# A change to a kernel

A Trainium2 kernel in raw Bass. Each change is traced through the code before it is run; then its result is given, and at the end why.

## The inputs

From the reference program:

~~~python
D_MODEL = 2048
BATCH = 1
SEQ = 256
DEPTH = 1
DEC_BATCH = 8
DEC_SEQ = 4
PAST_LEN = 1024
PAGE_SIZE = 128
HEAD_DIM = 128
A_GROUPS = ((128, 1), (512, 4), (2048, 16))
A_HPG = 2
A_HEADS = A_HPG * len(A_GROUPS)
A_QBLK = 128
B_HEADS = 4
B_BLOCK = 256
B_TOPK = 3
B_QBLK = 128
C_CHUNK = 128
C_GROUPS = 4
C_GROUP_DIM = 128
C_WIDTH = C_GROUPS * C_GROUP_DIM
D_WINDOWS = (2, 4, 8, 16)
D_GROUP_DIM = 128
D_WIDTH = len(D_WINDOWS) * D_GROUP_DIM
D_STATE = max(D_WINDOWS) - 1
D_FF = 5632
CONV_W = 3
REL_BUCKETS = 32
REL_MAX_EXACT = 16
REL_MAX_DIST = 2048
N_BIAS_HEADS = A_HEADS + B_HEADS
N_BRANCH = 4
EPS = 1e-6
NEG = -1e30
A_W = A_HEADS * HEAD_DIM
A_OUT = A_HPG * HEAD_DIM
B_W = B_HEADS * HEAD_DIM
OFF_AQ = 0
OFF_AK = OFF_AQ + A_W
OFF_AV = OFF_AK + A_W
OFF_BQ = OFF_AV + A_W
OFF_BK = OFF_BQ + B_W
OFF_BV = OFF_BK + B_W
OFF_C = OFF_BV + B_W
OFF_D = OFF_C + 2 * C_WIDTH
OFF_G = OFF_D + D_WIDTH
N_IN = OFF_G + N_BRANCH * D_MODEL
~~~

The reference program's inputs, by name, type and shape:

~~~text
x_prompt: float32 [1, 256, 2048]
x_sample: float32 [8, 4, 2048]
cache_win0: float32 [1, 8, 128, 2, 2, 128]
cache_win1: float32 [1, 8, 512, 2, 2, 128]
cache_win2: float32 [1, 8, 1024, 2, 2, 128]
cache_k: float32 [1, 80, 128, 4, 128]
cache_v: float32 [1, 80, 128, 4, 128]
page_table: int32 [8, 8]
state_pool: float32 [1, 8, 15, 512]
state_conv: float32 [1, 8, 2, 11264]
rel_bias_table: float32 [32, 10]
norm_mix_pre: float32 [1, 2048]
w_in: float32 [1, 2048, 13568]
c_ln_g: float32 [1, 512]
c_ws: float32 [1, 4, 128, 128]
c_bs: float32 [1, 4, 128]
d_w: float32 [1, 4, 128, 128]
d_scale: float32 [1, 512]
p_a: float32 [1, 256, 2048]
p_b: float32 [1, 512, 2048]
p_c: float32 [1, 512, 2048]
p_d: float32 [1, 512, 2048]
w_o: float32 [1, 2048, 2048]
norm_mix_post: float32 [1, 2048]
norm_ffn_pre: float32 [1, 2048]
w_up: float32 [1, 2048, 11264]
conv_w: float32 [1, 3, 11264]
conv_b: float32 [1, 11264]
w_down: float32 [1, 5632, 2048]
norm_ffn_post: float32 [1, 2048]
~~~

## The kernel

This version passes the check below. Parts that the changes do not touch are left out, as marked.

~~~python
from contextlib import ExitStack
import numpy as np
import concourse.bass as bass
from concourse import mybir
F32 = mybir.dt.float32
F32R = mybir.dt.float32r
I32 = mybir.dt.int32
ALU = mybir.AluOpType
ACT = mybir.ActivationFunctionType
AX = mybir.AxisListType
P = 128
D_MODEL, KC = 2048, 16
NP_TOK, NB, NT = 256, 8, 4
NS = NB * NT
TOK = NP_TOK + NS
# ... lines 16 to 23 left out
D_FF = 5632
FC = D_FF // P
# ... lines 26 to 32 left out
N_O = 14
# ... lines 34 to 37 left out
N_GATE, N_PROJ, SLOTS = 64, 16, 7
U_PROJ = U_MIX + N_GATE
U_GATE = U_PROJ + N_PROJ
# ... lines 41 to 48 left out
        self.sem, self.known, self.key = sem, known, key
# ... lines 50 to 105 left out
def build(nc, known, d, o, ctx):
    def sem(name):
        return ctx.enter_context(nc.semaphore(name))
    base = (nc.sbuf_base + 63) // 32 * 32
    CH = TOK * 4
    R_XN = base
    R_Z = R_XN + 2 * KC * CH
    R_RAW = R_Z + 49152
    R_SPLIT = R_RAW + N_RAW * 8192
    R_M = R_SPLIT + 2 * N_SPLIT * 8192
    R_VTOK = R_M + N_O * CH
    R_U = R_VTOK + 2 * 1280 * 4 + 256
    R_SMALL = R_M + 2 * KC * CH
    assert R_U + 10240 <= R_SMALL
    def sb(name, shape, dt, at):
        return nc.alloc_sbuf_tensor_at(name, shape, dt, offset=at)
    small = [R_SMALL]
    def keep(name, shape, dt=F32):
        n = 4
        for s in shape[1:]:
            n *= s
        at = small[0]
        small[0] += (n + 31) // 32 * 32
        return sb(name, shape, dt, at)
    xn_hi = sb("xn_hi", [P, KC, TOK], F32R, R_XN)
    xn_lo = sb("xn_lo", [P, KC, TOK], F32R, R_XN + KC * CH)
    Z = sb("Z", [P, N_MIX, TOK], F32, R_Z)
    w_raw = [sb(f"w_raw{s}", [P, SEG, UNIT_COLS], F32, R_RAW + 8192 * s) for s in range(N_RAW)]
    w_hi = [sb(f"w_hi{s}", [P, SEG, UNIT_COLS], F32R, R_SPLIT + 8192 * s) for s in range(N_SPLIT)]
    w_lo = [sb(f"w_lo{s}", [P, SEG, UNIT_COLS], F32R, R_SPLIT + 8192 * (N_SPLIT + s)) for s in range(N_SPLIT)]
    x_nat = sb("x_nat", [P, 3, D_MODEL], F32, R_Z)
    xw = sb("xw", [P, KC, TOK], F32, R_Z + 3 * D_MODEL * 4)
    sq_a = sb("sq_a", [P, 4, SEG, TOK], F32, R_Z + 3 * D_MODEL * 4)
    oh_prompt = sb("oh_prompt", [33, 4, 384], F32, R_Z + 3 * D_MODEL * 4 + KC * CH)
    x_T = sb("x_T", [P, KC, TOK], F32, R_M)
    prow = sb("prow", [88, 4, P], F32, R_M + KC * CH)
    nrow = sb("nrow", [72, P], F32, R_M + KC * CH + 2048)
    tabx = sb("tabx", [33, N_HEADS, P], F32, R_M + KC * CH + 2560)
    urow = sb("urow", [P, 4, 384], F32, R_U)
    U = sb("U", [P, N_HEADS, 256], F32, R_U)
    xe_a = sb("xe_a", [P, 4, XE], F32, R_RAW)
    xe_b = sb("xe_b", [P, 4, XE], F32, R_RAW + 6784)
    pooled = sb("pooled", [P, 4, TOK], F32, R_RAW + 13568)
    vn = sb("vn", [P, 4, TOK], F32, R_RAW + 18176)
    vc_tok = sb("vc_tok", [P, 3, 512], F32, R_RAW + 22784)
    sq_c = sb("sq_c", [P, 4, TOK], F32, R_RAW + 13568)
    dw = sb("dw", [P, 4, P], F32, R_RAW + 28928)
    Lp = sb("Lp", [P, 2, 768], F32, R_SPLIT)
    PTp = sb("PTp", [P, 2, 768], F32, R_SPLIT + 6144)
    k_tok = sb("k_tok", [P, 3, 1280], F32, R_SPLIT + 12288)
    ws_nat = sb("ws_nat", [P, 4, P], F32, R_SPLIT + 27648)
    ws_T = sb("ws_T", [P, 4, P], F32, R_SPLIT + 29696)
    v_tok = sb("v_tok", [P, 2, 1280], F32, R_VTOK)
    O = sb("O", [P, N_O, TOK], F32, R_M)
    oh_sample = sb("oh_sample", [65, S_ALL], F32, R_RAW + 8192)
    oh_r = sb("oh_r", [65, OH_R], F32R, R_RAW + 8192 + (S_ALL * 4 + 31) // 32 * 32)
    k_half = sb("k_half", [P, 4, 512], F32, R_Z)
    w1 = sb("w1", [P, 4, 512], F32, R_Z + 8192)
    w0 = sb("w0", [P, 512], F32, R_Z + 16384)
    kt_2 = sb("kt_2", [P, HPG, 2, P], F32, R_Z + 18432)
    v_half = sb("v_half", [P, 4, 512], F32, R_Z + 20736)
    kt_1 = sb("kt_1", [P, HPG, 512], F32, R_Z + 28928)
    kt_0 = sb("kt_0", [P, HPG, P], F32, R_Z + 33024)
    bias_b = sb("bias_b", [P, PAST + NB * NS], F32, R_Z + 34560)
    bias_a = sb("bias_a", [P, 320 + NB * 96], F32, R_Z + 39680)
    sig = sb("sig", [P, 4, TOK], F32, R_Z + 44032)
    kt_b = sb("kt_b", [P, B_HEADS, 512], F32, R_VTOK)
    pt_b = sb("pt_b", [P, 9, B_HEADS, 32], F32, R_VTOK + 8192)
    qs_a = sb("qs_a", [P, 3, HPG, NT, 32], F32, R_VTOK + 12800)
    w2 = sb("w2", [P, 2, 512], F32, R_VTOK + 15872)
    sig_back = [sb(f"sig_back{s}", [P, 4, TOK], F32, R_XN + 4 * CH * s) for s in range(4)]
# ... lines 177 to 183 stand in the diff
    x1 = sb("x1", [P, KC, TOK], F32, R_Z + KC * CH)
    hist_c = sb("hist_c", [P, 2 * FC, 16], F32, R_Z + 2 * KC * CH)
    crow = sb("crow", [P, 11, P], F32, R_Z + 2 * KC * CH + 2 * FC * 64)
    sq_b = sb("sq_b", [P, 4, SEG, TOK], F32, R_XN)
    xw_b = sb("xw_b", [P, KC, TOK], F32, R_M)
    H = [sb(f"H{s}", [P, 4, HW], F32, R_M + 4896 * s) for s in range(2)]
    hc = [sb(f"hc{s}", [P, 4, HW], F32, R_M + 9792 + 4896 * s) for s in range(2)]
    act_hi = sb("act_hi", [P, 4, TOK], F32R, R_M + 19584)
    act_lo = sb("act_lo", [P, 4, TOK], F32R, R_M + 24192)
    tails = sb("tails", [P, 2 * FC, TAIL], F32, R_M + 28800)
    tail_rows = sb("tail_rows", [7 * TAIL, 13, P], F32, R_RAW)
    y_nat = sb("y_nat", [P, 3, D_MODEL], F32, R_XN)
    sq_f = sb("sq_f", [P, 4, SEG, TOK], F32, R_M)
    ident = keep("ident", [P, P])
    ones = keep("ones", [P, P])
    conv = keep("conv", [P, 4, 2 * FC])
    gains = keep("gains", [P, 72])
    stat = keep("stat", [P, 3, TOK])
    v_own = keep("v_own", [NS, 1280])
    z_own = keep("z_own", [P, 30, NS])
    tab = keep("tab", [33, N_HEADS])
    tab2 = keep("tab2", [65, N_HEADS])
    tab_a = keep("tab_a", [65, 3, 32])
    pages = keep("pages", [1, NB * NPG], I32)
    ramp = keep("ramp", [P, 64])
    spread = keep("spread", [NT, NS])
    same = keep("same", [NS, NB])
    rank = keep("rank", [P, 4])
    bs = keep("bs", [1, 4, P])
    bs_own = keep("bs_own", [1, 4, NB, NT])
    wd = keep("wd", [NS, 4, NB, NT])
    col = keep("col", [P, 16])
    qs_b = keep("qs_b", [P, B_HEADS, 32])
    R_X = small[0]
    tab_b = sb("tab_b", [65, NT, P], F32, R_X)
    tabr_b = sb("tabr_b", [65, NT, P], F32R, R_X + 2048)
    hist_rows = sb("hist_rows", [120, 512], F32, R_X + 4096)
    xd_rows = sb("xd_rows", [NS, 2, 512], F32, R_X + 6144)
    L_b = sb("L_b", [P, PAST + NS], F32, R_X)
    L_a = sb("L_a", [P, 416], F32, R_X + 4224)
    pt_a = sb("pt_a", [P, 4, NT, 32], F32, R_X + 5888)
    ob = sb("ob", [P, P], F32, R_X + 7936)
    oa = sb("oa", [P, 256], F32, R_X + 8448)
    v_own_a = sb("v_own_a", [96, 256], F32, R_X + 9472)
    small[0] += 10496
    if small[0] > nc.sbuf_usable_end:
        raise ValueError(f"SBUF: {small[0]} over {nc.sbuf_usable_end}")
    NORM = {"mix_pre": 0, "mix_post": 16, "ffn_pre": 32, "ffn_post": 48, "c_ln": 64, "d_scale": 68}
    ps = nc.alloc_psum_tensor("ps", [P, 8, 512], F32)
    u_dram = nc.dram_tensor("u_dram", [N_HEADS, P, 384], F32)
    x_dram = nc.dram_tensor("x_dram", [P, KC, TOK], F32)
    sig_dram = nc.dram_tensor("sig_dram", [N_PROJ, P, 4 * TOK], F32)
    def view(t, n_part, off, dims):
        a = t[:]
        return bass.AP(a.tensor, a.offset + off, [[a.ap[0][0], n_part]] + dims)
    pe = Count(sem("pe_done"), known, "pe")
    act = Count(sem("act_done"), known, "act")
    dve = Count(sem("dve_done"), known, "dve")
    pool = Count(sem("pool_done"), known, "pool")
    landed = {k: sem(f"landed_{k}") for k in
              ["prow", "nrow", "tab", "tab2", "oh_prompt", "x", "u", "x_saved", "hist", "ws", "dw", "small", "pages",
               "oh_sample", "x_back", "crow"]}
    x_landed = [sem(f"x_landed{q}") for q in range(4)]
    u_stored = [sem(f"u_stored{s}") for s in range(4)]
    w_landed = [sem(f"w_landed{s}") for s in range(N_RAW)]
    k_landed, v_landed = sem("k_landed"), sem("v_landed")
    win_landed = [sem(f"win{g}_landed") for g in range(3)]
    sig_saved = sem("sig_saved")
    sig_landed = [sem(f"sig_landed{s}") for s in range(4)]
    stored = sem("stored")
    copied = sem("copied")
    n_stored = [0, 0]
    hi_ready, lo_ready, unit_done = sem("hi_ready"), sem("lo_ready"), sem("unit_done")
    keys_turned, scored = sem("keys_turned"), sem("scored")
    keys_even, keys_odd = sem("keys_even"), sem("keys_odd")
# ... lines 259 to 265 stand in the diff
    conv_step = sem("conv_step")
    gelu_done, act_f, act_hi_ready, act_ready = sem("gelu_done"), sem("act_f"), sem("act_hi_ready"), sem("act_ready")
    block = ctx.enter_context(nc.Block())
    def store(e, dst, src):
        n_stored[0] += 16
        e.dma_start(dst, src).then_inc(stored, 16)
    units = []
    for slot in range(HPG):
        for m in range(2):
            units.append(([(Q_A + 2 * g + slot, K_A + 2 * g + slot, 2 * g + slot, 2 * g + slot) for g in range(3)],
                          slot, m))
    for h in range(B_HEADS):
        for m in range(2):
            units.append(([(Q_B + h, K_B + h, A_HEADS + h, A_HEADS + h)], 2 + h, m))
    NU = len(units)
    NA = NU - 2 * B_HEADS
    def room(k):
        if k < NA:
            return 3 * (k % 2), 768 * (k % 2), k % 3, 6 * 512
        return (k - NA) % 6, 256 * (k % 3), k % 3, (6 + k % 2) * 512
    def ahead(k):
        return min(k + (2 if k >= NA - 1 else 1), NU - 1)
    def unit_no(u0, per, i, j):
        if isinstance(i, int):
            return u0 + per * i + j, (u0 + per * i + j) // N_RAW, j % N_RAW, j % N_SPLIT
        return i * per + (u0 + j), i * (per // N_RAW) + (u0 + j) // N_RAW, j % N_RAW, j % N_SPLIT
    def ffn_unit(i, j):
        if isinstance(i, int) and i == 0:
            return unit_no(U_FFN, 12, 0, j)
        return unit_no(U_FFN - 4, 12, i, j)
    @block.sync
    def _(sp):
        sp.dma_start(x_nat[0:NS, 2, :], d["x_sample"].rearrange("n t c -> (n t) c")).then_inc(landed["x"], 16)
        for q in range(4):
            cols = slice(512 * q, 512 * q + 512)
            sp.dma_start(x_nat[:, 0:2, cols], d["x_prompt"][0, :, cols].rearrange("(m p) c -> p m c", p=P))\
                .then_inc(x_landed[q], 16)
        for name, dst, src in (
                ("nrow", nrow[0:16, :], d["norm_mix_pre"][0].rearrange("(c p) -> c p", p=P)),
                ("nrow", nrow[16:32, :], d["norm_mix_post"][0].rearrange("(c p) -> c p", p=P)),
                ("nrow", nrow[32:48, :], d["norm_ffn_pre"][0].rearrange("(c p) -> c p", p=P)),
                ("nrow", nrow[48:64, :], d["norm_ffn_post"][0].rearrange("(c p) -> c p", p=P)),
                ("nrow", nrow[64:68, :], d["c_ln_g"][0].rearrange("(c p) -> c p", p=P)),
                ("nrow", nrow[68:72, :], d["d_scale"][0].rearrange("(c p) -> c p", p=P)),
                ("tab", tab[0:32, :], d["rel_bias_table"])):
            sp.dma_start(dst, src).then_inc(landed[name], 16)
        def load(no, src):
            u, _, slot, _ = no
            if not isinstance(u, int) or u >= N_RAW:
                need = u - (N_RAW - 1)
                if not isinstance(need, int):
                    need = sp.snap(sp.to_reg(need))
                    sp.wait_ge(landed["x"], 16)
                sp.wait_ge(lo_ready, need)
            sp.dma_start(w_raw[slot][:, 0:src.shape[1], 0:src.shape[2]], src).then_inc(w_landed[slot], 16)
        def rows(w, r0, k, c0, n=UNIT_COLS):
            return w[bass.ds(r0, k * P), bass.ds(c0, n)].rearrange("(k p) c -> p k c", p=P)
        w_in, w_up, w_down = d["w_in"][0], d["w_up"][0], d["w_down"][0]
        def mix_group(i, h, g):
            for j in range(4):
# ... lines 326 to 328 left out
        for name, dst, src in (
# ... lines 330 to 340 left out
            sp.dma_start(dst, src).then_inc(landed[name], 16)
# ... lines 342 to 346 left out
        sp.dma_start(U[:, :, :], bass.AP(u_dram.ap().tensor, P - 1, [[383, P], [P * 384, N_HEADS], [1, 256]]))\
            .then_inc(landed["u"], 16)
# ... lines 349 to 387 left out
        for row, dst, n in ((0, 0, 32), (0, 32, 32), (32, 64, 1)):
            sp.dma_start(oh_sample[dst:dst + n, :], d["c_sample"][row:row + n, :]).then_inc(landed["oh_sample"], 16)
        def page_loads(n, cache, half, dst, landed_at):
            for q in range(4):
                page = sp.value_load(pages[0:1, n * NPG + 4 * half + q:n * NPG + 4 * half + q + 1], min_val=0,
                                     max_val=cache.shape[0] - 1)
                sp.dma_start(dst[:, q:q + 1, :], cache[bass.ds(page, 1)].rearrange("a p h e -> p a (h e)"))\
# ... lines 395 to 417 left out
        def gate_load(v):
# ... lines 419 to 421 left out
            elif v < N_GATE + N_PROJ:
                i, b = (v - N_GATE) // 4, v % 4
                load(unit_no(U_MIX, 16, 0, v), rows(d["p_" + "abcd"[b]][0], 0, P_CHUNKS[b], i * UNIT_COLS))
        def sig_load(p):
            if p >= 4:
                sp.wait_ge(p_used, p - 3)
            sp.dma_start(sig_back[p % 4][:, :, :], sig_dram.ap()[p]).then_inc(sig_landed[p % 4], 16)
        sp.wait_ge(pe.sem, pe.at(("S", NA - 1)))
        sp.wait_ge(dve.sem, dve.at(("oc", 2)))
        sp.wait_ge(pool.sem, pool.at("z_own"))
        sp.wait_ge(landed["pages"], 16)
# ... lines 433 to 436 left out
        sp.wait_ge(dve.sem, dve.at(("P", NU - 1)))
# ... lines 438 to 460 left out
        sp.wait_ge(sig_saved, 16 * N_PROJ)
        for p in range(4):
            sig_load(p)
        for p in range(N_PROJ):
            gate_load(N_GATE + p + 4)
            if p + 4 < N_PROJ:
# ... lines 467 to 471 left out
        def up(i):
            for v in range(2):
                for j in range(4):
                    load(ffn_unit(i, 4 * v + j), rows(w_up, j * 512, SEG, i * UNIT_COLS + v * D_FF))
# ... lines 476 to 487 left out
        for c in range(7):
            nk = 13 if c < 2 * FC - 84 else 12
            r = c * TAIL
            for t, rows_out in ((0, o[8][0, 0]), (2, o[16][0].rearrange("n t c -> (n t) c"))):
                k = rows_out.shape[0]
                dst = bass.AP(rows_out.tensor, rows_out.offset + c * P, [[2 * D_FF, k], [7 * P, nk], [1, P]])
# ... lines 494 to 504 left out
    def _(e):
        e.memset(ident[:, :], 0.0).then_inc(pool.sem, pool.step("ident0"))
        e.memset(ones[:, :], 1.0).then_inc(pool.sem, pool.step("ones"))
        e.wait_ge(pool.sem, pool.at("ident0"))
        e.affine_select(out=ident[:, :], in_=ident[:, :], compare_op=ALU.not_equal, fill=1.0, base=0,
                        pattern=[[-1, P]], channel_multiplier=1).then_inc(pool.sem, pool.step("ident"))
        e.wait_ge(pool.sem, pool.at("ident"))
        e.memset(tab[32:33, :], NEG).then_inc(pool.sem, pool.step("tab_neg"))
        e.wait_ge(pool.sem, pool.at("tab_neg"))
        e.memset(tab2[64:65, :], NEG).then_inc(pool.sem, pool.step("tab2_neg"))
        e.wait_ge(pool.sem, pool.at("tab2_neg"))
        e.memset(tab_a[:, :, :], 0.0).then_inc(pool.sem, pool.step("tab_a0"))
        e.memset(tab_b[:, :, :], 0.0).then_inc(pool.sem, pool.step("tab_b0"))
        e.wait_ge(lo_ready, U_MIX)
        e.wait_ge(z_copied, 11)
        e.memset(xe_a[:, :, 0:HIST], 0.0).then_inc(pool.sem, pool.step("xe0"))
        e.tensor_copy(xe_a[:, :, HIST:XS], Z[:, X_D:N_MIX, 0:NP_TOK]).then_inc(pool.sem, pool.step("xe1"))
        for c in range(4):
            e.tensor_copy(view(xe_a, P, c * XE + XS + HIST, [[HIST + NT, NB], [1, NT]]),
                          view(Z, P, (X_D + c) * TOK + NP_TOK, [[NT, NB], [1, NT]]))\
                .then_inc(pool.sem, pool.step(("xe2", c)))
        e.wait_ge(pool.sem, pool.at(("xe2", 3)))
        e.wait_ge(dve.sem, dve.at("xe_hist"))
        e.tensor_tensor(xe_b[:, :, 1:XE], xe_a[:, :, 1:XE], xe_a[:, :, 0:XE - 1], ALU.add)\
            .then_inc(pool.sem, pool.step("s2"))
        e.wait_ge(pool.sem, pool.at("s2"))
        e.tensor_tensor(xe_a[:, 1:4, 3:XE], xe_b[:, 1:4, 3:XE], xe_b[:, 1:4, 1:XE - 2], ALU.add)\
            .then_inc(pool.sem, pool.step("s4"))
        e.wait_ge(pool.sem, pool.at("s4"))
        e.tensor_tensor(xe_b[:, 2:4, 7:XE], xe_a[:, 2:4, 7:XE], xe_a[:, 2:4, 3:XE - 4], ALU.add)\
            .then_inc(pool.sem, pool.step("s8"))
        e.wait_ge(pool.sem, pool.at("s8"))
        e.tensor_tensor(xe_a[:, 3, 15:XE], xe_b[:, 3, 15:XE], xe_b[:, 3, 7:XE - 8], ALU.add)\
            .then_inc(pool.sem, pool.step("s16"))
        e.wait_ge(act.sem, act.at("ws_T"))
        e.affine_select(out=ws_T[:, :, :], in_=ws_T[:, :, :], compare_op=ALU.is_ge, fill=0.0, base=0,
                        pattern=[[0, 4], [1, P]], channel_multiplier=-1).then_inc(pool.sem, pool.step("ws_T"))
        e.tensor_copy(z_own[:, Q_A:V_A, :], Z[:, Q_A:V_A, NP_TOK:TOK]).then_inc(pool.sem, pool.step("z_own0"))
        e.tensor_copy(view(z_own, P, V_A * NS, [[3 * NS, HPG], [NS, 3], [1, NS]]),
                      view(Z, P, V_A * TOK + NP_TOK, [[TOK, HPG], [2 * TOK, 3], [1, NS]]))\
            .then_inc(pool.sem, pool.step("z_own1"))
        e.tensor_copy(z_own[:, Q_B:V_B, :], Z[:, Q_B:V_B, NP_TOK:TOK]).then_inc(pool.sem, pool.step("z_own"))
        e.wait_ge(landed["oh_sample"], 48)
        e.tensor_copy(oh_r[:, 0:R_CAUSAL], oh_sample[:, 0:R_CAUSAL]).then_inc(pool.sem, pool.step("oh_r0"))
        e.tensor_copy(oh_r[:, R_CAUSAL:OH_R], oh_sample[:, S_CAUSAL:S_SELF]).then_inc(pool.sem, pool.step("oh_r"))
        e.memset(qs_b[:, :, :], 0.0).then_inc(pool.sem, pool.step("qb0"))
        e.wait_ge(stored, n_stored[1])
        e.memset(pt_a[:, :, :, :], 0.0).then_inc(pool.sem, pool.step("pt_a0"))
        e.wait_ge(pe.sem, pe.at(("PV", NU - 1)))
        e.memset(pt_b[:, :, :, :], 0.0).then_inc(pool.sem, pool.step("pt_b0"))
        e.memset(qs_a[:, :, :, :, :], 0.0).then_inc(pool.sem, pool.step("qa0"))
        e.wait_ge(pool.sem, pool.at("qa0"))
        def sample_queries(n):
            if n:
                e.wait_ge(pe.sem, pe.at(("own_b", n - 1)))
            e.tensor_copy(qs_b[:, :, 0:NT], view(z_own, P, n * NT + Q_B * NS, [[NS, B_HEADS], [1, NT]]))\
                .then_inc(q_put, 1)
            if n:
                e.wait_ge(pe.sem, pe.at(("s_a", n - 1)))
            for h in range(HPG):
                e.tensor_copy(view(qs_a, P, 128 * h + h, [[256, 3], [32, NT]]),
# ... lines 566 to 571 stand in the diff
            e.tensor_tensor(x1[:, 4 * q:4 * q + 4, :], x1[:, 4 * q:4 * q + 4, :], m_T[:, 4 * q:4 * q + 4, :],
                            ALU.add).then_inc(pool.sem, pool.step(("x1", q)))
        e.wait_ge(dve.sem, dve.at("hist_c"))
        e.wait_ge(dve.sem, dve.at(("ffn_pre", "lo", 3)))
        for s in range(2):
            e.memset(H[s][:, :, 0:2], 0.0).then_inc(pool.sem, pool.step(("H0", s)))
        with e.Fori(0, 11) as i:
            e.wait_ge(conv_step, i * 24)
            for s in range(2):
                for k in range(2):
                    e.tensor_copy(view(H[s], P, HS + k, [[HW, 4], [NT + 2, NB]]),
                                  view(hist_c, P, i * 64 + (FC * s * 16 + k), [[16, 4], [2, NB]]))\
                        .then_inc(hist_put, 1)
            for s in range(2):
                e.wait_ge(h_copied, i * 4 + (2 * s + 2))
                e.tensor_copy(view(tails, P, i * (4 * TAIL) + FC * s * TAIL, [[TAIL, 4], [1, 2]]),
                              H[s][:, :, NP_TOK:HS]).then_inc(tails_put, 1)
                for k in range(2):
                    e.tensor_copy(view(tails, P, i * (4 * TAIL) + (FC * s * TAIL + 2 + k), [[TAIL, 4], [2, NB]]),
                                  view(H[s], P, HS + NT + k, [[HW, 4], [NT + 2, NB]])).then_inc(tails_put, 1)
        for q in (0, 2):
            e.wait_ge(dve.sem, dve.at(("ffn_post", "w", 4 * q + 3)))
            e.tensor_tensor(m_T[:, 4 * q:4 * q + 4, :], m_T[:, 4 * q:4 * q + 4, :], x1[:, 4 * q:4 * q + 4, :],
                            ALU.add).then_inc(pool.sem, pool.step(("yf", q)))
    @block.scalar
    def _(e):
        def hi(no, k=SEG, n=UNIT_COLS):
            u, r, slot, s = no
            e.wait_ge(w_landed[slot], r * 16 + 16)
            if not isinstance(u, int) or u >= N_SPLIT:
                e.wait_ge(unit_done, u - 1)
            e.activation(w_hi[s][:, 0:k, 0:n], w_raw[slot][:, 0:k, 0:n], ACT.Copy).then_inc(hi_ready, 1)
        def squares(tag, src, sq, q, ready):
            for s, v in ready:
                e.wait_ge(s, v)
            e.activation(sq[:, q], src[:, 4 * q:4 * q + 4, :], ACT.Square).then_inc(act.sem, act.step((tag, "sq", q)))
        def root(tag):
            e.wait_ge(dve.sem, dve.at((tag, "var")))
            e.activation(stat[:, 1, :], stat[:, 0, :], ACT.Sqrt).then_inc(act.sem, act.step((tag, "sd")))
        def norm_hi(tag, src, q):
            e.wait_ge(dve.sem, dve.at((tag, "w", 4 * q + 3)))
            e.activation(xn_hi[:, 4 * q:4 * q + 4, :], src[:, 4 * q:4 * q + 4, :], ACT.Copy)\
                .then_inc(act.sem, act.step((tag, "hi", q)))
        for c in range(1, KC, 2):
            e.wait_ge(pe.sem, pe.at(("xT", c)))
            e.activation(x_T[:, c, :], ps[:, 5, 0:TOK], ACT.Copy).then_inc(act.sem, act.step(("x_T", c)))
        e.wait_ge(dve.sem, dve.at(("x_T", KC - 2)))
        e.wait_ge(act.sem, act.at(("x_T", KC - 1)))
        e.dma_start(x_dram.ap(), x_T[:, :, :]).then_inc(landed["x_saved"], 16)
        for q in range(4):
            squares("mix_pre", x_T, sq_a, q, [])
        hi(unit_no(0, 8, 0, 0))
        root("mix_pre")
        hi(unit_no(0, 8, 0, 1))
        def bias_rows(h0, h1):
            for h in range(h0, h1):
                e.wait_ge(pe.sem, pe.at(("urow", h)))
                if h >= 4:
                    e.wait_ge(u_stored[h % 4], 16 * (h // 4))
# ... lines 631 to 641 left out
        def z_out(g, side, n, done):
            e.wait_ge(unit_done, done)
            e.activation(Z[:, bass.ds(g * 4, n), :], ps[:, 4 * side:4 * side + n, 0:TOK], ACT.Copy).then_inc(z_copied, 1)
# ... lines 645 to 661 left out
        e.dma_start(ws_nat[:, :, :], d["c_ws"][0].rearrange("g t s -> t g s")).then_inc(landed["ws"], 16)
        e.wait_ge(lo_ready, U_MIX)
        e.dma_start(dw[:, :, :], d["d_w"][0].rearrange("g c e -> c g e")).then_inc(landed["dw"], 16)
        e.dma_start(hist_rows[:, :], d["state_pool"][0].rearrange("n j c -> (n j) c")).then_inc(landed["hist"], 16)
# ... lines 666 to 682 left out
        e.wait_ge(landed["x_saved"], 16)
# ... lines 684 to 713 left out
        e.wait_ge(dve.sem, dve.at(("P", NU - 1)))
        e.wait_ge(stored, n_stored[1])
        def gate_hi(v):
            if v < N_GATE + N_PROJ:
                hi(unit_no(U_MIX, 16, 0, v), k=SEG if v < N_GATE else P_CHUNKS[v % 4])
            elif v < N_GATE + N_PROJ + 2:
                hi(unit_no(U_GATE, 8, 0, v - N_GATE - N_PROJ))
# ... lines 721 to 741 left out
                .then_inc(act.sem, act.step(("E_b", n)))
        def out_a(n):
            e.wait_ge(pe.sem, pe.at(("pv_a", n)))
            e.wait_ge(dve.sem, dve.at(("rs_a", n)))
            e.activation(oa[:, :], ps[:, 3, 128:384], ACT.Identity, scale=col[:, 5:6])\
                .then_inc(act.sem, act.step(("oa", n)))
        def out_b(n):
            e.wait_ge(pe.sem, pe.at(("pv_b", n)))
            e.wait_ge(dve.sem, dve.at(("rs_b", n)))
            e.activation(ob[:, :], ps[:, 3, 0:P], ACT.Identity, scale=col[:, 2:3])\
                .then_inc(act.sem, act.step(("ob", n)))
        def near_keys(n):
            e.wait_ge(pe.sem, pe.at(("kTa", 0, n)))
            e.activation(kt_1[:, 0, :], ps[:, 0, :], ACT.Copy).then_inc(act.sem, act.step(("kt_a", 0, n)))
        def far_keys(n):
            e.wait_ge(pe.sem, pe.at(("kTa", 2, n)))
            e.activation(kt_2[:, :, :, :], view(ps, P, 0, [[256, HPG], [P, 2], [1, P]]), ACT.Copy)\
                .then_inc(act.sem, act.step(("kt_a", 2, n)))
        gate_hi(0)
        for k in range(2):
            e.wait_ge(pe.sem, pe.at(("bias_b", k)))
            e.activation(bias_b[:, 512 * k:512 * k + 512], ps[:, 4 + k, :], ACT.Copy)\
                .then_inc(act.sem, act.step(("bias_b", k)))
        gate_hi(1)
        e.wait_ge(pool.sem, pool.at("pt_b0"))
        for v in range(N_GATE):
            n, t = v // SLOTS, v % SLOTS
            new, old = n < NB, 0 < n <= NB
            if v % 4 == 3:
                sigmoid(v // 4)
            if v == N_GATE - 2:
                e.wait_ge(dve.sem, dve.at(("o", NB - 1)))
                for h in range(2):
                    e.activation(O_hi[:, 7 * h:7 * h + 7, :], O[:, 7 * h:7 * h + 7, :], ACT.Copy)\
                        .then_inc(act.sem, act.step(("O_hi", h)))
            gate_hi(v + 2)
            if t == 0:
                if old:
                    probs_b(n - 1)
                if new:
                    even_keys(n, 0)
                if old:
                    exp_a(n - 1)
            if t == 1 and new:
                even_keys(n, 2)
            if t == 3:
                if new:
                    even_keys(n, 4)
                if old:
                    out_a(n - 1)
            if t == 4:
                if new:
                    even_keys(n, 6)
                if old:
                    out_b(n - 1)
            if t == 5 and new:
                near_keys(n)
            if t == 6 and new:
                far_keys(n)
                exp_b(n)
# ... lines 802 to 816 stand in the diff
                g = n // 4 - 1
                e.wait_ge(unit_done, U_GATE + 4 * g + 4)
                e.activation(m_T[:, 4 * g:4 * g + 4, :], ps[:, 4 * (g % 2):4 * (g % 2) + 4, 0:TOK], ACT.Copy)\
                    .then_inc(m_copied, 1)
                squares("mix_post", m_T, sq_b, g, [(m_copied, g + 1)])
        root("mix_post")
        for q in range(4):
            k = dve if q % 2 else pool
            squares("ffn_pre", x1, sq_b, q, [(k.sem, k.at(("x1", q)))])
        root("ffn_pre")
        for q in range(4):
            norm_hi("ffn_pre", xw_b, q)
        def h_out(i, s, done):
            e.wait_ge(unit_done, done)
            e.wait_ge(conv_step, i * 24)
            e.wait_ge(tails_put, i * 6)
            e.wait_ge(pool.sem, pool.at(("H0", 1)))
            src = ps[:, 4 * s:4 * s + 4, :]
            e.activation(H[s][:, :, 2:HS], src[:, :, 0:NP_TOK], ACT.Copy).then_inc(h_copied, 1)
            e.activation(view(H[s], P, HS + 2, [[HW, 4], [NT + 2, NB], [1, NT]]),
                         view(ps, P, 2048 * s + NP_TOK, [[512, 4], [NT, NB], [1, NT]]), ACT.Copy).then_inc(h_copied, 1)
        def act_high(i):
            e.wait_ge(act_f, i)
            e.activation(act_hi[:, :, 0:NP_TOK], hc[0][:, :, 0:NP_TOK], ACT.Copy).then_inc(act_hi_ready, 1)
            e.activation(view(act_hi, P, NP_TOK, [[TOK, 4], [NT, NB], [1, NT]]),
                         view(hc[0], P, HS, [[HW, 4], [NT + 2, NB], [1, NT]]), ACT.Copy).then_inc(act_hi_ready, 1)
        def window_copy(i, piece):
            if not isinstance(i, int):
                g, part, parts = WINDOW_PIECES[piece]
                first = NT * 512 if g < 2 else 0
                size = (WIN_LEN[g] * 512 - first) // parts
                rows = (32, 64, 64)[g]
                def flat(a, at):
                    a = a.rearrange("l n r v h e -> (l n) (r v h e)")
                    return a[bass.ds(i - 3, 1), at:at + size].rearrange("a (p x) -> p (a x)", p=rows)
                e.dma_start(flat(o[9 + g], part * size), flat(d[f"cache_win{g}"], first + part * size))\
                    .then_inc(copied, 16)
        def ffn_round(i):
            down = not isinstance(i, int) or i > 0
            early = isinstance(i, int) and i < 2
            u0 = ffn_unit(i, 0)[0]
            if not early:
                hi(ffn_unit(i, 0))
                hi(ffn_unit(i, 1))
            window_copy(i, 0)
            if early:
                hi(ffn_unit(i, 2))
            if down:
                act_high(i)
            for j in range(3 if early else 2, 6):
                hi(ffn_unit(i, j))
                if j in (3, 5):
                    window_copy(i, j // 2)
            h_out(i, 0, u0 + 4)
            hi(ffn_unit(i, 6))
            hi(ffn_unit(i, 7))
            window_copy(i, 3)
            for j in (8, 9):
                hi(ffn_unit(i, j) if down else ffn_unit(1, j - 8))
                window_copy(i, j - 4)
# ... lines 877 to 909 left out
    def _(e):
# ... lines 911 to 915 left out
        def variance(tag, bank, n, name):
            e.wait_ge(pe.sem, pe.at(name))
            e.tensor_scalar(stat[:, 0, :], ps[:, bank, 0:TOK], 1.0 / n, EPS, ALU.mult, ALU.add)\
# ... lines 919 to 946 left out
        e.wait_ge(landed["tab"], 16)
# ... lines 948 to 959 left out
        e.wait_ge(landed["tab2"], 32)
# ... lines 961 to 981 left out
        e.scalar_tensor_tensor(out=vn[:, :, :], in0=view(ps, P, 6 * 512, [[0, 4], [1, TOK]]), scalar=-1.0 / 512,
                               in1=Z[:, V_C:X_D, :], op0=ALU.mult, op1=ALU.add).then_inc(dve.sem, dve.step("xc"))
        e.wait_ge(landed["x_saved"], 16)
# ... lines 985 to 990 left out
        e.tensor_scalar(stat[:, 0, :], ps[:, 7, 0:TOK], 1.0 / 512, EPS, ALU.mult, ALU.add)\
# ... lines 992 to 1036 left out
        def logits(k):
# ... lines 1038 to 1041 left out
            e.wait_ge(pe.sem, pe.at(("S", k)))
            if k >= 2:
                e.wait_ge(pe.sem, pe.at(("PT", k - 2 if k < NA else max(NA - 2, k - 3))))
            e.scalar_tensor_tensor(out=view(Lp, P, lp, [[nk, ng], [1, nk]]),
                                   in0=view(ps, P, 512 * bank, [[512, ng], [1, nk]]), scalar=SCALE,
                                   in1=view(U, P, h0 * 256 + 256 - nk, [[512, ng], [1, nk]]),
                                   op0=ALU.mult, op1=ALU.add).then_inc(dve.sem, dve.step(("L", k)))
# ... lines 1049 to 1059 left out
                .then_inc(dve.sem, dve.step(("P", k)))
        e.wait_ge(landed["u"], 16)
# ... lines 1062 to 1066 left out
        def gate_lo(v):
            if v < N_GATE + N_PROJ:
                lo(unit_no(U_MIX, 16, 0, v), k=SEG if v < N_GATE else P_CHUNKS[v % 4])
            elif v < N_GATE + N_PROJ + 2:
                lo(unit_no(U_GATE, 8, 0, v - N_GATE - N_PROJ))
# ... lines 1072 to 1090 left out
        def logits_a(n):
            e.wait_ge(pe.sem, pe.at(("s_a", n)))
            e.scalar_tensor_tensor(out=L_a[:, 0:320], in0=ps[:, 3, 0:320], scalar=SCALE, in1=bias_a[:, 0:320],
                                   op0=ALU.mult, op1=ALU.add).then_inc(dve.sem, dve.step(("L_a0", n)))
            then(e.scalar_tensor_tensor(out=L_a[:, 320:416], in0=ps[:, 3, 320:416], scalar=SCALE,
                                        in1=view(bias_a, P, n * 96 + 320, [[1, 96]]),
                                        op0=ALU.mult, op1=ALU.add), "L_a", n)
# ... lines 1098 to 1109 left out
        def logits_b(n, half):
# ... lines 1111 to 1113 left out
            e.tensor_reduce(col[:, 6 + 2 * half:8 + 2 * half], view(ps, P, 2 * 512, [[BLOCK_KEYS, 2], [1, BLOCK_KEYS]]),
                            AX.X, ALU.add).then_inc(dve.sem, dve.step(("blocks", n)))
            e.scalar_tensor_tensor(out=L_b[:, 512 * half:512 * half + 512], in0=ps[:, 2, :], scalar=SCALE,
                                   in1=bias_b[:, 512 * half:512 * half + 512], op0=ALU.mult, op1=ALU.add)\
                .then_inc(dve.sem, dve.step(("L_b0" if half == 0 else "L_b1", n)))
        def select_b(n):
            e.wait_ge(pe.sem, pe.at(("own_b", n)))
            e.scalar_tensor_tensor(out=L_b[:, PAST:PAST + NS], in0=ps[:, 3, 448:448 + NS], scalar=SCALE,
                                   in1=view(bias_b, P, n * NS + PAST, [[1, NS]]), op0=ALU.mult, op1=ALU.add)\
# ... lines 1123 to 1126 left out
                                        in1=rank[:, :], op0=ALU.is_equal, op1=ALU.mult), "ranks", n)
            then(e.tensor_reduce(col[:, 11:12], col[:, 12:16], AX.X, ALU.max), "last", n)
            then(e.tensor_scalar(col[:, 12:16], col[:, 12:16], col[:, 11:12], NEG,
                                 ALU.is_equal, ALU.mult), "drop", n)
            then(e.tensor_tensor(L_b[:, 0:PAST], L_b[:, 0:PAST],
                                 view(col, P, 12, [[1, N_BLOCKS], [0, BLOCK_KEYS]]), ALU.add), "masked", n)
            e.tensor_reduce(col[:, 0:1], L_b[:, :], AX.X, ALU.max, negate=True)\
                .then_inc(dve.sem, dve.step(("nm_b", n)))
        def near_keys(n):
            e.wait_ge(pe.sem, pe.at(("kTa", 1, n)))
            e.tensor_copy(kt_1[:, 1, :], ps[:, 1, :]).then_inc(dve.sem, dve.step(("kt_a", 1, n)))
        def last_keys(n):
            e.wait_ge(pe.sem, pe.at(("kTa", 3, n)))
            e.tensor_copy(kt_0[:, :, :], view(ps, P, 512, [[P, HPG], [1, P]])).then_inc(dve.sem, dve.step(("kt_a", 3, n)))
        def out(n):
            e.wait_ge(pe.sem, pe.at(("ot", n)))
            e.tensor_copy(view(O, P, n * NT + NP_TOK, [[TOK, HPG + B_HEADS], [1, NT]]),
                          view(ps, P, 3 * 512 + 384, [[NT, HPG + B_HEADS], [1, NT]]))\
                .then_inc(dve.sem, dve.step(("o", n)))
        for v in range(N_GATE):
            n, t = v // SLOTS, v % SLOTS
            new, old = n < NB, 0 < n <= NB
            if t == 0 and new:
                odd_keys(n, 1)
            if t == 1 and new:
                odd_keys(n, 3)
            if t == 1 and old:
                sums_done(n - 1)
            if t == 2 and old:
                probs_a(n - 1)
            if t == 3 and new:
                odd_keys(n, 5)
            if t == 4 and new:
                odd_keys(n, 7)
            if t == 5:
                if old:
                    out(n - 1)
                if new:
                    near_keys(n)
            if t == 6 and new:
                last_keys(n)
            gate_lo(v + 2)
            if t == 0 and old:
                logits_a(n - 1)
            if t == 2 and new:
                logits_b(n, 0)
            if t == 5 and new:
                logits_b(n, 1)
                select_b(n)
            if v == N_GATE - 2:
                for h in range(2):
                    e.wait_ge(act.sem, act.at(("O_hi", h)))
                    e.tensor_tensor(O_lo[:, 7 * h:7 * h + 7, :], O[:, 7 * h:7 * h + 7, :],
                                    O_hi[:, 7 * h:7 * h + 7, :].bitcast(F32), ALU.subtract)\
                        .then_inc(dve.sem, dve.step(("O_lo", h)))
        def merge(p):
            i, b = p // 4, p % 4
            e.wait_ge(unit_done, U_PROJ + p + 1)
            e.wait_ge(sig_landed[b], 16 * i + 16)
# ... lines 1186 to 1202 stand in the diff
                                ALU.subtract).then_inc(merged_lo, 1)
        with e.Fori(0, 2) as i:
            for j in range(2, 10):
                lo(unit_no(U_GATE, 8, i, j))
        variance("mix_post", 3, D_MODEL, ("mix_post", "ss", 3))
        e.wait_ge(pe.sem, pe.at("histc"))
        e.tensor_copy(view(hist_c, P, 0, [[1, 1408]]), view(ps, P, 0, [[1, 1408]])).then_inc(dve.sem, dve.step("hist_c"))
        rstd("mix_post")
        e.wait_ge(m_copied, 4)
        e.wait_ge(landed["x_back"], 16)
        for q in range(4):
            scaled("mix_post", m_T, m_T, q)
            if q % 2:
                e.wait_ge(dve.sem, dve.at(("mix_post", "w", 4 * q + 3)))
                e.tensor_tensor(x1[:, 4 * q:4 * q + 4, :], x1[:, 4 * q:4 * q + 4, :], m_T[:, 4 * q:4 * q + 4, :],
                                ALU.add).then_inc(dve.sem, dve.step(("x1", q)))
        e.wait_ge(dve.sem, dve.at(("x1", 3)))
        e.wait_ge(pool.sem, pool.at(("x1", 2)))
        for q in range(4):
            e.memset(m_T[:, 4 * q:4 * q + 4, :], 0.0).then_inc(y_added, 1)
        variance("ffn_pre", 3, D_MODEL, ("ffn_pre", "ss", 3))
        rstd("ffn_pre")
        norm("ffn_pre", xw_b, x1, lambda q: None)
        def conv_pair(i, s, k):
            if k == 0:
                e.wait_ge(h_copied, i * 4 + (2 * s + 2))
                e.wait_ge(hist_put, i * 4 + (2 * s + 2))
            base = 12 * s + 6 * (k // 2)
            for tap in range(3):
                for c in (k, k + 1):
                    w = [view(conv, P, i * 4 + (FC * s + c + 88 * r), [[1, 1]]) for r in range(4)]
                    src = H[s][:, c, tap:tap + HW - 2]
                    dst = hc[s][:, c, 0:HW - 2]
                    if tap == 0:
                        e.tensor_scalar(dst, src, w[0], w[3], ALU.mult, ALU.add).then_inc(conv_step, 1)
                    else:
                        e.wait_ge(conv_step, i * 24 + (base + 2 * (tap - 1) + (c - k) + 1))
                        e.scalar_tensor_tensor(out=dst, in0=src, scalar=w[tap], in1=dst, op0=ALU.mult, op1=ALU.add)\
                            .then_inc(conv_step, 1)
        def product(i):
            e.wait_ge(gelu_done, i)
            e.wait_ge(conv_step, i * 24)
            e.tensor_tensor(hc[0][:, :, 0:HW - 2], hc[0][:, :, 0:HW - 2], hc[1][:, :, 0:HW - 2], ALU.mult)\
                .then_inc(act_f, 1)
        def act_low(i):
            e.wait_ge(act_hi_ready, i * 2)
            e.tensor_tensor(act_lo[:, :, 0:NP_TOK], hc[0][:, :, 0:NP_TOK], act_hi[:, :, 0:NP_TOK].bitcast(F32),
                            ALU.subtract).then_inc(act_ready, 1)
            lo_own = view(act_lo, P, NP_TOK, [[TOK, 4], [NT, NB], [1, NT]])
            hi_own = act_hi[:, :, NP_TOK:TOK].rearrange("p c (n t) -> p c n t", t=NT).bitcast(F32)
            e.tensor_tensor(lo_own, view(hc[0], P, HS, [[HW, 4], [NT + 2, NB], [1, NT]]), hi_own,
                            ALU.subtract).then_inc(act_ready, 1)
        def y_add(i, j, no):
            e.wait_ge(unit_done, no[0] + 1)
            e.wait_ge(y_added, i * 4 + (j - 0))
            e.tensor_tensor(m_T[:, 4 * j:4 * j + 4, :], ps[:, 4 * (j % 2):4 * (j % 2) + 4, 0:TOK],
                            m_T[:, 4 * j:4 * j + 4, :], ALU.add).then_inc(y_added, 1)
        def ffn_round(i):
            fixed = isinstance(i, int)
            down, before = not fixed or i > 0, not fixed or i > 1
# ... lines 1263 to 1311 left out
        for q in range(4):
            scaled("ffn_post", m_T, m_T, q)
            if q % 2:
                e.wait_ge(dve.sem, dve.at(("ffn_post", "w", 4 * q + 3)))
                e.tensor_tensor(m_T[:, 4 * q:4 * q + 4, :], m_T[:, 4 * q:4 * q + 4, :], x1[:, 4 * q:4 * q + 4, :],
                                ALU.add).then_inc(dve.sem, dve.step(("yf", q)))
# ... lines 1318 to 1324 left out
    def _(e):
# ... lines 1326 to 1346 left out
        e.wait_ge(landed["x"], 16)
# ... lines 1348 to 1363 left out
        e.wait_ge(landed["nrow"], 16 * 6)
# ... lines 1365 to 1367 left out
        e.wait_ge(landed["prow"], 32)
# ... lines 1369 to 1372 left out
        e.wait_ge(landed["oh_prompt"], 16)
# ... lines 1374 to 1411 left out
        e.wait_ge(landed["ws"], 16)
# ... lines 1413 to 1421 left out
        e.wait_ge(landed["hist"], 16)
# ... lines 1423 to 1433 left out
        e.wait_ge(landed["small"], 16 * 5)
# ... lines 1435 to 1450 left out
        e.wait_ge(landed["dw"], 16)
# ... lines 1452 to 1462 left out
            mm.then_inc(pe.sem, pe.step(("S", k)))
# ... lines 1464 to 1471 left out
            e.wait_ge(dve.sem, dve.at(("P", k)))
# ... lines 1473 to 1684 left out
        for p in range(N_PROJ):
            if p == 1:
                e.wait_ge(sig_ready, N_PROJ)
            if p >= 2:
                e.wait_ge(p_used, p - 1)
            b = p % 4
            unit(unit_no(U_MIX, 16, 0, N_GATE + p), O_hi, O_lo, O_CHUNK[b], p % 2, True, True, k=P_CHUNKS[b])
        with e.Fori(0, 2) as i:
            for g in range(2):
                e.wait_ge(m_copied, i * (1 + g))
                e.wait_ge(p_used, 15 + g)
                for j in range(4):
                    if g == 0 and j % 3 == 0:
                        e.wait_ge(merged_lo, 4 if j else 3)
# ... lines 1699 to 1702 left out
        e.wait_ge(landed["crow"], 16 * 8)
        for k in range(11):
            mm = turn(view(ps, P, k * P, [[1, P]]), crow[:, k, :], P)
# ... lines 1706 to 1757 left out
_INS = ["x_prompt", "x_sample", "cache_win0", "cache_win1", "cache_win2", "cache_k", "cache_v", "page_table",
        "state_pool", "state_conv", "rel_bias_table", "norm_mix_pre", "w_in", "c_ln_g", "c_ws", "c_bs", "d_w",
# ... lines 1760 to 1780 left out
~~~

## The check

Each version is built for the chip and then run in the instruction-level simulator with its race detector on. The run must end, and the outputs must be finite and agree with the reference within bounds. A version can fail by a data race, a semaphore race, a deadlock, NaN or inf, wrong values, a read of memory that it has not written, or a refusal by the build. The simulator fills memory that was never written with NaN and refuses most reads of bytes that still belong to an earlier tile. The race detector takes semaphore waits and drains, with what follows from them, as order. Queue order serves between TensorE's matmuls and transposes, except in the row-tile case below; on another engine it does not order a compute instruction's write after an earlier compute instruction's read, whatever the distance. It also counts as data races, when nothing orders them, two engines on one PSUM bank and 32-partition quadrant, reads included; two matmuls from different row tiles of one tiling mode into one bank and quadrant; and two Pool instructions in which different Q7 cores both read or both write the same 16 partitions, the cores being counted from each operand's start partition. A wait on an engine's compute instruction covers its earlier compute instructions. Most reads of SBUF or PSUM bytes last written under another tensor's name are refused, padding included.

## Change 1, to the kernel above

~~~diff
--- before.py
+++ after.py
@@ -177,7 +177,7 @@
     O_hi = sb("O_hi", [P, N_O, TOK], F32R, R_Z)
     O_lo = sb("O_lo", [P, N_O, TOK], F32R, R_Z + N_O * CH)
     acc = sb("acc", [P, 4, TOK], F32, R_Z + 2 * N_O * CH + 4 * CH)
-    tmp = sb("tmp", [P, 4, TOK], F32, R_Z + 2 * N_O * CH + 8 * CH)
+    tmp = [sb(f"tmp{s}", [P, 4, TOK], F32, R_XN + (16 + 4 * s) * CH) for s in range(2)]
     M_hi = sb("M_hi", [P, KC, TOK], F32R, R_M)
     M_lo = sb("M_lo", [P, KC, TOK], F32R, R_M + KC * CH)
     m_T = sb("m_T", [P, KC, TOK], F32, R_Z)
@@ -259,7 +259,7 @@
     q_put = sem("q_put")
     z_copied = sem("z_copied")
     sig_ready, p_used = sem("sig_ready"), sem("p_used")
-    merge_step, merged_f, merged_hi, merged_lo = sem("merge_step"), sem("merged_f"), sem("merged_hi"), sem("merged_lo")
+    summed, merged_hi, merged_lo = sem("summed"), sem("merged_hi"), sem("merged_lo")
     m_copied = sem("m_copied")
     y_added = sem("y_added")
     h_copied, hist_put, tails_put = sem("h_copied"), sem("hist_put"), sem("tails_put")
@@ -566,6 +566,19 @@
                               view(z_own, P, n * NT + (Q_A + h) * NS, [[2 * NS, 3], [1, NT]])).then_inc(q_put, 1)
         for n in range(NB):
             sample_queries(n)
+        for p in range(N_PROJ):
+            if p % 4:
+                e.wait_ge(p_used, p + 1)
+                if p % 4 > 1:
+                    e.wait_ge(summed, 3 * (p // 4) + p % 4 - 1)
+                e.tensor_tensor(acc[:, :, :], acc[:, :, :], tmp[p % 2][:, :, :], ALU.add).then_inc(summed, 1)
+        e.wait_ge(merged_lo, 4)
+        e.dma_start(x1[:, :, :], x_dram.ap()).then_inc(landed["x_back"], 16)
+        for c in range(8):
+            rows_in = d["state_conv"][0].rearrange("n t c -> (n t) c")
+            e.dma_start(crow[16 * c:16 * c + 16, :, :],
+                        bass.AP(rows_in.tensor, rows_in.offset + c * P, [[2 * D_FF, 16], [8 * P, 11], [1, P]]))\
+                .then_inc(landed["crow"], 16)
         e.wait_ge(landed["x_back"], 16)
         for q in (0, 2):
             e.wait_ge(dve.sem, dve.at(("mix_post", "w", 4 * q + 3)))
@@ -802,15 +815,8 @@
         for p in range(N_PROJ):
             gate_hi(N_GATE + p + 2)
             if p % 4 == 3:
-                e.wait_ge(merged_f, p // 4 + 1)
+                e.wait_ge(summed, 3 * (p // 4) + 3)
                 e.activation(M_hi[:, p - 3:p + 1, :], acc[:, :, :], ACT.Copy).then_inc(merged_hi, 1)
-        e.wait_ge(merged_lo, 4)
-        e.dma_start(x1[:, :, :], x_dram.ap()).then_inc(landed["x_back"], 16)
-        for c in range(8):
-            rows_in = d["state_conv"][0].rearrange("n t c -> (n t) c")
-            e.dma_start(crow[16 * c:16 * c + 16, :, :],
-                        bass.AP(rows_in.tensor, rows_in.offset + c * P, [[2 * D_FF, 16], [8 * P, 11], [1, P]]))\
-                .then_inc(landed["crow"], 16)
         for n in range(2, 18):
             hi(unit_no(U_GATE, 8, 0, n))
             if n % 4 == 1:
@@ -1186,17 +1192,15 @@
             if b == 0 and i:
                 e.wait_ge(merged_lo, i)
             if b >= 2:
-                e.wait_ge(merge_step, i * 2 + (b - 1))
-            dst = tmp if b else acc
+                e.wait_ge(summed, 3 * i + b - 2)
+            if b == 1 and i:
+                e.wait_ge(summed, 3 * i)
+            dst = tmp[p % 2] if b else acc
             e.tensor_tensor(dst[:, :, :], ps[:, 4 * (p % 2):4 * (p % 2) + 4, 0:TOK], sig_back[b][:, :, :], ALU.mult)\
                 .then_inc(p_used, 1)
-            if b:
-                e.wait_ge(p_used, p + 1)
-                e.tensor_tensor(acc[:, :, :], acc[:, :, :], tmp[:, :, :], ALU.add)\
-                    .then_inc(merge_step if b < 3 else merged_f, 1)
         for p in range(N_PROJ):
+            merge(p)
             gate_lo(N_GATE + p + 2)
-            merge(p)
             if p % 4 == 3:
                 e.wait_ge(merged_hi, p // 4 + 1)
                 e.tensor_tensor(M_lo[:, p - 3:p + 1, :], acc[:, :, :], M_hi[:, p - 3:p + 1, :].bitcast(F32),
~~~

### Trace

1. Hunks in order.
 - `tmp` becomes two tensors at `R_XN + (16 + 4 * s) * CH`. It was one, at `R_Z` + 36 CH.
 - `merge_step` and `merged_f` go and `summed` comes.
 - Pool gains the twelve `acc += tmp` adds, then `merged_lo` 4, the `x1` load and the eight `crow` loads.
 - ScalarE waits `summed` in place of `merged_f` and loses those DMAs.
 - VectorE's `merge` loses the adds and takes `summed` waits, with `dst = tmp[p % 2]`.
 - `merge(p)` now precedes `gate_lo(N_GATE + p + 2)`.

2. Bytes. TOK is 256 + 32 = 288, so CH = 1152. `sig_back` covers R_XN chunks 0 to 15, `tmp0` 16 to 19 and `tmp1` 20 to 23, all below chunk 32 where `R_Z` starts. The new bytes are the first eight chunks of `xn_lo`. Can a gate matmul still read them when `merge(1)` writes `tmp1`? `e.wait_ge(unit_done, U_PROJ + p + 1)` with p = 1 needs the second projection unit, which PE issues after all 64 gate units. The Trainium skill's TensorE page says matmuls complete in program order, so those reads are over.

3. Later tenants of the same bytes. `sq_b` holds 16 chunks (8192 = SEG * UNIT_COLS * 4 with 512 columns, so SEG = 4) and ends where `tmp0` starts. The new `xn_lo` for the FFN and `y_nat` (24576 bytes, into `tmp1`) come after "ffn_pre". All of that follows `merged_lo` 4, hence `merged_hi` 4, hence `summed` 12, the last Pool read of `tmp`. Each slot is written under its own name before Pool reads it.

4. Pool's side, first round.
 - p = 0 is skipped.
 - p = 1 waits `p_used` 2: `merge(0)` wrote `acc` (1), `merge(1)` wrote `tmp1` (2). The add gives `summed` 1.
 - p = 2 waits `p_used` 3 and `summed` 0 + 2 - 1 = 1; it reads `tmp0` and gives 2.
 - p = 3 waits `p_used` 4 and `summed` 2; it reads `tmp1` and gives 3.
 A middle trip, p = 10 (i = 2, b = 2), waits `p_used` 11 and `summed` 7; nine, less those of b = 2 and 3, is indeed seven. The last, p = 15, waits 16 and `summed` 11 and gives 12. Counts agree.

5. Does VectorE overwrite a slot that Pool still reads?
 - b = 2 at p = 4i + 2 writes `tmp0`, last read by sum 3i - 1; the wait is `summed` 3i.
 - b = 3 writes `tmp1`, last read by sum 3i + 1; the wait is 3i + 1.
 - b = 1 with i > 0 writes `tmp1`, last read by sum 3i; the wait is 3i.
 - At p = 1 there is no earlier reader, and at p = 2 the wait for 0 is trivially true while `tmp0` is fresh.
 The last trip, p = 15, waits `summed` 10, the sum of p = 13 which used `tmp1`. Each reader is covered.

6. Is `acc` safe across three engines? At p = 4, VectorE writes `acc` after `e.wait_ge(merged_lo, i)` with i = 1. That subtraction waited `merged_hi` 1, whose ScalarE copy waited `summed` 3. So the Pool adds, the copy and the subtraction are all behind. Pool's first add of round 1 needs `p_used` 6, which follows the write. `M_hi` at p = 15 waits `summed` 3 * 3 + 3 = 12, the full total. Arithmetic order is acc + b1 + b2 + b3 as before.

7. Can `summed` be met by different increments? Only Pool increments it. Within a round the adds wait for each other; between rounds, sum 3i + 1 waits `p_used` 4i + 2, behind `merge(4i)`, behind `merged_lo` i, behind sum 3i. `p_used` comes from VectorE alone, which the PSUM page calls strict FIFO.

8. Moving `merge(p)` ahead of `gate_lo`: a cycle? `merge(p)` needs unit N_GATE + p. The gate loop ended with `gate_lo(65)`, so the low halves of units 64 and 65 exist before `merge(0)`; `merge(2)` needs unit 66, produced in trip 0. PE at p waits `p_used` p - 1, given by `merge(p - 2)`. ScalarE's `gate_hi(N_GATE + p + 2)` waits `unit_done` u - 1, which is unit N_GATE + p finished, not dependent on trip p's low half. Its wait for `summed` 3i + 3 comes after `gate_hi` of unit N_GATE + p + 2, so the needed units are already fed. SP's `sig_load(p + 4)` waits `p_used` p + 1, from `merge(p)`, whose own `sig_back` was loaded four trips earlier. At p = 15, `gate_lo(81)` is U_GATE + 1, whose high half ScalarE made before waiting `summed` 12. PE's gate unit 3 waits `merged_lo` 4, which needs no later unit. No cycle.

9. The DMAs leave ScalarE, which had its own wait on `x_saved`. Is the DRAM read of `x_dram` still ordered after the save? VectorE prints `e.wait_ge(landed["x_saved"], 16)` long before its merges, and Pool waits `merged_lo` 4, so yes. The target `x1`, R_Z chunks 16 to 31, overlays `O_lo` (14 to 27) and old key tiles. PE's projections, the last readers of `O_lo`, ended before `merge(15)`.

10. `crow` starts at R_Z + 36864 + 5632 = 42496 and ends at 48128. `acc` ends at 41472, clear of it. `sig` (44032 to 48640) underlies it: its stores ended before SP passed `sig_saved` 16 * 16, and `sig_landed` carries that to VectorE. `bias_a` ends at 44032; its VectorE reads precede the merges. `hist_c` overlays `acc`, but VectorE writes it after M_lo 3.

11. Consumers: Pool and VectorE wait `x_back` 16, PE waits `crow` 16 * 8 = 128, the full sum of eight increments. Pool reaches these DMAs only after its `sample_queries` loop, which needs nothing from the merges. The copies neither cast nor transpose, so the DMA page allows GpSimd as issuer. Each crow load has 16 * 11 = 176 short runs, a modest ring load.

12. Does ScalarE lose an order with its removed `merged_lo` wait? Its `m_T` copy, over `O_hi`, waits `unit_done` U_GATE + 4, and PE passed `merged_lo` 4 for unit 3 of that group. `sq_b` over `sig_back` follows that as well. `M_hi` over `O` follows `summed`, behind `p_used` and VectorE's `O_lo` subtraction. Those orders survive.

13. Legality: the Pool adds take fp32 SBUF operands, no PSUM, all from partition 0, so each Q7 core keeps its own partitions. VectorE still does the PSUM multiply with one PSUM input. Whether left-out lines mention `merged_f`, `merge_step` or the old `tmp` cannot be seen; every printed use is converted.

14. Weighing: no fault follows from the printed lines. The riskiest new access is VectorE's rewrite of `tmp1` at p = 4i + 1 against Pool's read from p = 4i - 1, closed by `e.wait_ge(summed, 3 * i)`. Next is the Pool-issued load over `O_lo`, closed by `e.wait_ge(merged_lo, 4)`. The forecast is a pass.

Verdict before the run: it passes the check (chance of passing: 90 in 100).

### Result

The version passed the check. It also gave the right result on a Trainium2 chip.

## Why change 1 passed

A near version failed with a data race:

~~~text
RaceCondition: Single-core race (core 0)
WRITE(tmp1_108) without proper synchronization with prior op WRITE(w_raw0_52) that updates w_landed0 to 464, but this WRITE only waited on w_landed0 >= 448. The prior op is SDMA packets on HWDGE queue of SP (qSPDynamicHW) engines 0,1,2,3,4,5,6,7,8,9,10,11,12,13,14,15 (#434 on engine 0).
Prior Instruction I-2482 :  SP DMACopy wait:S[lo_ready]>=109 out=[dt.float32@w_raw0_52_set:[[2048, 128], [512, 2], [1, 512]]] in=[dt.float32@in_p_a_set+512:[[2048, 128], [262144, 2], [1, 512]]] queue=qSPDynamicHW mode=Copy oob_is_err=True cce_op=AluOpType.bypass single_packet=False ant_dge_precooked=True  update:S[w_landed0]+=16
[cut]
~~~

From that version to this one:

~~~diff
--- before.py
+++ after.py
@@ -178,5 +178,5 @@
     O_lo = sb("O_lo", [P, N_O, TOK], F32R, R_Z + N_O * CH)
     acc = sb("acc", [P, 4, TOK], F32, R_Z + 2 * N_O * CH + 4 * CH)
-    tmp = [sb(f"tmp{s}", [P, 4, TOK], F32, R_Z + 2 * N_O * CH + (8 + 4 * s) * CH) for s in range(2)]
+    tmp = [sb(f"tmp{s}", [P, 4, TOK], F32, R_XN + (16 + 4 * s) * CH) for s in range(2)]
     M_hi = sb("M_hi", [P, KC, TOK], F32R, R_M)
     M_lo = sb("M_lo", [P, KC, TOK], F32R, R_M + KC * CH)
~~~

The easiest place to break was the home of the second `tmp` slot. The passing line is `R_XN + (16 + 4 * s) * CH`. With CH = 1152, `tmp1` takes bytes 23040 to 27648 from `R_XN`, inside `xn_lo`, above `sig_back` (16 chunks) and below `R_Z` (chunk 32). `merge(1)` writes it only after `e.wait_ge(unit_done, U_PROJ + p + 1)`, behind the gate units.

The near version differs only in that line: `R_Z + 2 * N_O * CH + (8 + 4 * s) * CH`. There `tmp1` runs from `R_Z` + 46080 to `R_Z` + 50688, but `R_RAW = R_Z + 49152`. Its last 1536 bytes lie in `w_raw0`. The message names exactly that pair: I-2482, a load of `in_p_a` into `w_raw0`, brings `w_landed0` to 464, while the `tmp1` write had waited only for 448. That write is likely `merge(1)`'s; the printed part of the message gives no id for it. The rule, from the check and the message, is that a DMA's write must be ordered with an engine's write to the same bytes.

Reuse of the two slots is held by `e.wait_ge(summed, 3 * i + b - 2)` and `e.wait_ge(summed, 3 * i)`, which cover Pool's reads: exactly at b = 1 and b = 3, and with one sum to spare at b = 2 for i > 0 (the last reader is sum 3i - 1, the wait is 3i).

The trace in hindsight. The forecast was right. Step 2 decided it by adding up the chunks: `tmp0` 16 to 19, `tmp1` 20 to 23, clear of `sig_back` and of `R_Z`. Step 5 closed the slot reuse; its recount holds: at p = 15 the wait is 3 * 3 + 1 = 10, the sum of p = 13.

Step 13's doubt, whether left-out lines still use `merged_f`, `merge_step` or the old `tmp`, is settled by the pass. Steps 2 and 8 also leaned partly on left-out lines: PE's gate units as the last readers of `xn_lo`, and the bodies of `lo` and `unit`. The simulator's pass supports both; the chip's right result is separate evidence.

To carry over. When a scratch tile is doubled, add up in bytes where the second copy ends against the start of the next region, and find the wait that puts its first write after the last user of those bytes.
